# A change to a kernel

A Trainium2 kernel in raw Bass. Each change is traced through the code before it is run; then its result is given, and at the end why.

## The inputs

From the reference program:

~~~python
D_MODEL = 1024
BATCH = 1
SEQ = 1024
DEPTH = 1
DEC_BATCH = 8
DEC_SEQ = 1
PAST_LEN = 4096
PAGE_SIZE = 128
MEM_LEN = 256
CONV_CH = 512
CONV_WIDTH = 31
SWA_HEADS = 8
SWA_KV_HEADS = 2
SWA_GROUP = SWA_HEADS // SWA_KV_HEADS
SWA_HEAD_DIM = 64
WINDOW = 128
BLOCK = WINDOW
SWA_SCALE = SWA_HEAD_DIM ** -0.5
MEM_HEADS = 4
MEM_HEAD_DIM = 128
MEM_SCALE = MEM_HEAD_DIM ** -0.5
REL_BUCKETS = 32
REL_MAX_DIST = 128
PEER_HEADS = 8
PEER_N_KEYS = 128
PEER_N_EXPERTS = PEER_N_KEYS * PEER_N_KEYS
PEER_DK = 128
PEER_DK_HALF = PEER_DK // 2
PEER_TOPK = 16
PEER_BLOCK = 128
N_BRANCH = 3
EPS = 1e-6
NEG_INF = -1e30
W_GLU = 2 * CONV_CH
W_Q = SWA_HEADS * SWA_HEAD_DIM
W_KV = SWA_KV_HEADS * SWA_HEAD_DIM
W_QM = MEM_HEADS * MEM_HEAD_DIM
W_GATE = N_BRANCH * D_MODEL
IN_COLS = W_GLU + W_Q + 2 * W_KV + W_QM + W_GATE
IN_SPLITS = (W_GLU, W_GLU + W_Q, W_GLU + W_Q + W_KV, W_GLU + W_Q + 2 * W_KV, W_GLU + W_Q + 2 * W_KV + W_QM)
~~~

The reference program's inputs, by name, type and shape:

~~~text
x_prompt: float32 [1, 1024, 1024]
x_sample: float32 [8, 1, 1024]
cache_conv: float32 [1, 8, 30, 512]
cache_swa_k: float32 [1, 8, 128, 2, 64]
cache_swa_v: float32 [1, 8, 128, 2, 64]
cache_mem_k: float32 [1, 8, 256, 4, 128]
cache_mem_v: float32 [1, 8, 256, 4, 128]
mem_prompt: float32 [1, 256, 1024]
rel_bias_table: float32 [32, 8]
norm1_g: float32 [1, 1024]
w_in: float32 [1, 1024, 5376]
conv_dw_w: float32 [1, 31, 512]
conv_dw_b: float32 [1, 512]
conv_ln_g: float32 [1, 512]
conv_ln_b: float32 [1, 512]
w_conv_out: float32 [1, 512, 1024]
swa_sinks: float32 [1, 8]
w_swa_out: float32 [1, 512, 1024]
mem_norm_g: float32 [1, 1024]
w_mem_kv: float32 [1, 1024, 1024]
w_mem_out: float32 [1, 512, 1024]
w_out: float32 [1, 1024, 1024]
norm2_g: float32 [1, 1024]
peer_w_q: float32 [1, 1024, 1024]
peer_keys: float32 [1, 8, 2, 128, 64]
peer_w_down: float32 [1, 16384, 1024]
peer_w_up: float32 [1, 16384, 1024]
final_norm_g: float32 [1024]
~~~

## The kernel

This version passes the check below. Parts that the changes do not touch are left out, as marked.

~~~python
from contextlib import ExitStack
import concourse.bass as bass
from concourse import mybir
import math
import numpy as np
ALU = mybir.AluOpType
ACT = mybir.ActivationFunctionType
AX = mybir.AxisListType
F32 = mybir.dt.float32
U32 = mybir.dt.uint32
P = 128
D = 1024
SEQ = 1024
NB = 8
T = SEQ + NB
KD = D // P
NT = SEQ // P
# ... lines 18 to 26 left out
MSCALE = 128 ** -0.5
# ... lines 28 to 30 left out
HEADS = 8
TOPK = 16
SLOTS = HEADS * TOPK
NKEYS = 128
# ... lines 35 to 38 left out
DRING = 8
URING = 4
SEL_OPS = HEADS * 24 + 4
def build_kernel(nc, x_prompt, x_sample, xT, memT, w_chunks, w_gates, w_o, w_q, keysT, bias_tab, onehot, sinks_bc,
# ... lines 43 to 47 left out
    scratch_x1 = nc.dram_tensor("scratch_x1", (T, D), F32, kind="Internal").ap()
    scratch_xb = nc.dram_tensor("scratch_xb", (NB, D), F32, kind="Internal").ap()
# ... lines 50 to 52 left out
    with ExitStack() as ctx:
        arena = ctx.enter_context(nc.sbuf_tensor("arena", [P, 52100], F32))
        consts = ctx.enter_context(nc.sbuf_tensor("constants", [P, 1000], F32))
        psum = ctx.enter_context(nc.psum_tensor("psum", [P, 8, 512], F32))
        def sem(name):
            return ctx.enter_context(nc.semaphore(name))
        def at(offset, *shape):
            n = math.prod(shape)
            v = arena[:, offset:offset + n]
            names = "abcde"[:len(shape)]
            if len(shape) > 1:
                v = v.rearrange(f"p ({' '.join(names)}) -> p {' '.join(names)}",
                                **{n: s for n, s in zip(names, shape)})
            return v
        ident = consts[:, 0:128]
        ones = consts[:, 128:256]
        eps = consts[:, 256:257]
# ... lines 70 to 88 left out
        MG = 32768
# ... lines 90 to 94 left out
        def wait_loop(eng, sem, value):
            if isinstance(value, int) and value <= 0:
                return
            eng.wait_ge(sem, value)
            if not isinstance(value, int):
                eng.sem_inc(passed, 1)
        stores = sem("stores")
        n_stores = [0]
        def store(eng, dst, src):
            n_stores[0] += 16
            eng.dma_start(dst, src).then_inc(stores, 16)
# ... lines 106 to 125 left out
        with nc.Block() as block:
# ... lines 127 to 144 left out
            def _(pool):
                pool.memset(ident, 0.0).then_inc(initialised, 1)
                pool.memset(ones, 1.0).then_inc(initialised, 1)
                pool.memset(eps, EPS).then_inc(initialised, 1)
# ... lines 149 to 157 left out
            def _(act):
                act.wait_ge(initialised, 5)
                act.wait_ge(loads, 16 * 11)
                for k in range(2 * KD):
# ... lines 162 to 164 left out
                    act.activation(sq[:, k % 2, 0:src.shape[1]], src, ACT.Square).then_inc(squared, 1)
                act.wait_ge(summed, 2 * KD)
                act.activation(std.rearrange("p (g n) -> p g n", g=3), groups(0), ACT.Sqrt, bias=eps,
                               scale=1.0 / D).then_inc(std_ready, 1)
                act.activation(stdm, psum[:, 3, 0:MEM], ACT.Sqrt, bias=eps, scale=1.0 / D).then_inc(std_ready, 1)
# ... lines 170 to 197 left out
            def _(pe):
# ... lines 199 to 209 left out
                for i, (kind, c) in enumerate(CHUNKS):
# ... lines 211 to 215 left out
                    for k in range(KD):
                        if i == 0:
                            pe.wait_ge(h_ready, k + 1)
                        first, last = k == 0, k == KD - 1
# ... lines 220 to 248 left out
            def _(dve):
                n = [0]
                def link(ins):
                    n[0] += 1
                    ins.then_inc(dve1, 1)
# ... lines 254 to 256 left out
                for k in range(KD):
                    dve.scalar_tensor_tensor(out=hT[:, k, :], in0=hT[:, k, :], scalar=g1s[:, k:k + 1], in1=std,
                                             op0=ALU.mult, op1=ALU.mult).then_inc(h_ready, 1)
                link(dve.reciprocal(stdm, stdm))
                for k in range(KD):
                    dve.scalar_tensor_tensor(out=mT[:, k, :], in0=mT[:, k, :], scalar=gms[:, k:k + 1], in1=stdm,
                                             op0=ALU.mult, op1=ALU.mult).then_inc(h_ready, 1)
# ... lines 264 to 272 left out
                for c in range(NC):
                    acc = yT[:, c, 0:SEQ]
# ... lines 275 to 296 left out
        with nc.Block() as block:
# ... lines 298 to 316 left out
            def _(dve):
                for g in range(3):
                    dve.wait_ge(lsum, g + 1)
                    for c in range(NC):
                        y = yT[:, c, g * GC:(g + 1) * GC]
                        dve.scalar_tensor_tensor(out=y, in0=psum[:, g, 0:GC], scalar=-1.0 / CH, in1=y,
                                                 op0=ALU.mult, op1=ALU.add).then_inc(lcent, 1)
                dve.wait_ge(lcent, 3 * NC)
                for g in range(3):
                    dve.wait_ge(lstd, g + 1)
                    dve.reciprocal(lnstd[:, g, :], lnstd[:, g, :]).then_inc(lrec, 1)
                    dve.wait_ge(lrec, g + 1)
                    for c in range(NC):
                        y = yT[:, c, g * GC:(g + 1) * GC]
                        dve.tensor_tensor(y, y, lnstd[:, g, :], ALU.mult).then_inc(lnorm, 1)
            @block.scalar
            def _(act):
                for g in range(3):
                    for c in range(NC):
                        act.wait_ge(lcent, g * NC + c + 1)
                        act.activation(sq4[:, g, c, :], yT[:, c, g * GC:(g + 1) * GC], ACT.Square).then_inc(lsq, 1)
# ... lines 338 to 365 left out
        bias = at(MG, HEADS, 2 * P)
# ... lines 367 to 429 left out
        with nc.Block() as block:
# ... lines 431 to 458 left out
            def _(pool):
# ... lines 460 to 469 left out
                for c in range(NC):
# ... lines 471 to 473 left out
                    qmm_d = bass.AP(tensor=arena.ap().tensor if callable(arena.ap) else arena,
                                    offset=Q0 + 6408 + 33 * c * NB, ap=[[52100, P], [33, NB]])
# ... lines 476 to 586 left out
            def _(dve):
                n_ = [0]
                def link(ins):
                    n_[0] += 1
                    ins.then_inc(dve2, 1)
# ... lines 592 to 594 left out
                for s in range(NU + 1):
                    if s < NU:
# ... lines 597 to 602 left out
                        if kind == "swa":
                            bb = (bias if n else bias0)[:, 4 * hf:4 * hf + 4, :]
                            link(dve.scalar_tensor_tensor(out=prob[:, b], in0=S, scalar=SCALE, in1=bb,
                                                          op0=ALU.mult, op1=ALU.add))
                            link(dve.tensor_reduce(mx[:, b], prob[:, b], AX.X, ALU.max))
                            link(dve.tensor_tensor(mx[:, b], mx[:, b], sink[:, 4 * hf:4 * hf + 4], ALU.max))
                            link(dve.tensor_tensor(es[:, b], sink[:, 4 * hf:4 * hf + 4], mx[:, b], ALU.subtract))
                            dve.tensor_scalar(nm[:, b], mx[:, b], -1.0, None, ALU.mult).then_inc(pre_done, 1)
                        else:
                            link(dve.tensor_reduce(mx[:, b], S, AX.X, ALU.max))
                            dve.tensor_scalar(nm[:, b], mx[:, b], -MSCALE, None, ALU.mult).then_inc(pre_done, 1)
                    if s >= 1:
# ... lines 615 to 617 left out
                        if units[u][0] == "swa":
                            link(dve.tensor_tensor(rs[:, b], rs[:, b], es[:, b], ALU.add))
                        link(dve.reciprocal(rd[:, b], rs[:, b]))
                        dve.tensor_tensor(prob[:, b], prob[:, b],
                                          rd[:, b].unsqueeze(2).broadcast_to([P, 4, 2 * P]), ALU.mult)\
# ... lines 623 to 626 left out
                link(dve.scalar_tensor_tensor(out=sw, in0=psum[0:32, 0:2, 0:WIN + 1], scalar=SCALE,
                                              in1=bias_s[0:32], op0=ALU.mult, op1=ALU.add))
                link(dve.tensor_reduce(mxs[0:32], sw, AX.X, ALU.max))
                link(dve.tensor_tensor(mxs[0:32], mxs[0:32], sink_s[0:32], ALU.max))
                link(dve.tensor_tensor(ess[0:32], sink_s[0:32], mxs[0:32], ALU.subtract))
                dve.tensor_scalar(nms[0:32], mxs[0:32], -1.0, None, ALU.mult).then_inc(smax, 1)
                dve.wait_ge(kr_used, NB)
                link(dve.tensor_reduce(mxm[0:32], psum[0:32, 2, 0:MEM], AX.X, ALU.max))
                dve.tensor_scalar(nmm[0:32], mxm[0:32], -MSCALE, None, ALU.mult).then_inc(smax, 1)
                dve.wait_ge(sexp, 2)
                link(dve.tensor_tensor(rss[0:32], rss[0:32], ess[0:32], ALU.add))
                link(dve.reciprocal(rds[0:32], rss[0:32]))
                dve.tensor_tensor(sw, sw, rds[0:32].unsqueeze(2).broadcast_to([32, 2, WIN + 1]), ALU.mult)\
                   .then_inc(snorm, 1)
                link(dve.reciprocal(rdm[0:32], rsm[0:32]))
                dve.tensor_scalar(psm[0:32], psm[0:32], rdm[0:32], None, ALU.mult).then_inc(snorm, 1)
            @block.scalar
            def _(act):
# ... lines 645 to 654 left out
                act.activation(bias, turned_back, ACT.Copy).then_inc(bias_ready, 1)
                act.activation(bias0[:, :, P:2 * P], turned_back[:, :, P:2 * P], ACT.Copy).then_inc(bias_ready, 1)
                for s in range(NU + 2):
                    if s < NU:
# ... lines 659 to 664 left out
                        for i in range(4):
                            src = prob[:, b, i, :] if kind == "swa" else S[:, i, :]
                            ins = act.activation(prob[:, b, i, :], src, ACT.Exp, bias=nm[:, b, i:i + 1],
                                                 scale=1.0 if kind == "swa" else MSCALE,
                                                 accum_out=rs[:, b, i:i + 1])
                        ins.then_inc(exp_done, 1)
# ... lines 671 to 691 left out
                for j in range(2):
                    ins = act.activation(ps_[0:32, j, :], ps_[0:32, j, :], ACT.Exp, bias=nms[0:32, j:j + 1],
                                         accum_out=rss[0:32, j:j + 1])
                ins.then_inc(sexp, 1)
                act.wait_ge(smax, 2)
                act.activation(psm[0:32], psum[0:32, 2, 0:MEM], ACT.Exp, bias=nmm[0:32], scale=MSCALE,
                               accum_out=rsm[0:32]).then_inc(sexp, 1)
# ... lines 699 to 722 left out
        with nc.Block() as block:
# ... lines 724 to 754 left out
            def _(dve):
                n_add = 0
                for i, (m, br, g) in enumerate(pairs):
# ... lines 758 to 762 left out
                    dve.tensor_tensor(dst, gsig[:, i % 2, :], psum[:, 2 * (i % 4) + 1, 0:GC], ALU.mult)\
                       .then_inc(taken, 1)
                    if br:
                        dve.wait_ge(taken, i + 1)
                        dve.tensor_tensor(out, out, dst, ALU.add).then_inc(added, 1)
                        n_add += 1
        xb = at(0, NT, D)
        wq = at(8192, KD, D)
        keys = at(16384, HEADS, 2 * NKEYS)
        scur = at(18432, HEADS, 2, NKEYS)
        xcur = at(20480, D)
        x1cur = at(21504, D)
        gfb = at(22528, D)
        ybuf = at(23552, D)
# ... lines 777 to 785 left out
        sv = at(E1, HEADS, 2, TOPK)
        si = at(E1 + 256, HEADS, 2, TOPK).bitcast(U32)
        sif = at(E1 + 512, HEADS, 2, TOPK)
        best = at(E1 + 768, HEADS, TOPK)
        ci = at(E1 + 896, HEADS, TOPK).bitcast(U32)
        ij = at(E1 + 1024, HEADS, 2, TOPK).bitcast(U32)
        ijf = at(E1 + 1280, HEADS, 2, TOPK)
        pick = at(E1 + 1536, HEADS, 2, TOPK)
        idN = at(E1 + 1792, SLOTS).bitcast(U32)
        idD = at(E1 + 1920, SLOTS).bitcast(U32)
        idU = at(E1 + 2048, SLOTS).bitcast(U32)
        gateN = at(E1 + 2176, HEADS, TOPK)
        gateD = at(E1 + 2304, SLOTS)
        dots = at(E1 + 2432, SLOTS)
        coef = at(E1 + 2560, SLOTS)
        gel = at(E1 + 2688, SLOTS)
        diag = at(E1 + 2816, 4, P)
        xnext = at(E1 + 3328, D)
        assert E1 + 3328 + D <= MG
        wo = at(RG, KD, D)
        x1s = at(RG + 8192, D)
        xbs = at(RG + 9216, D)
        xin = at(21504, 2, D)
        g2b = at(23552, D)
        rowD = at(MG, DRING, D)
        rowU = at(MG + DRING * D, URING, D)
        R2 = NB * HEADS
        st2 = small[:, 320:352]
        st3 = small[:, 352:400]
        hsum, hrec = st3[:, 0:8], st3[:, 8:16]
        msq, mrec = st3[:, 16:17], st3[:, 17:18]
# ... lines 817 to 839 left out
        gD = [sem(f"down_rows_here{i}") for i in range(DRING)]
        gU = [sem(f"up_rows_here{i}") for i in range(URING)]
        dot_done = sem("dots_done")
# ... lines 843 to 847 left out
        diag_ready = sem("diagonal_ready")
        up_done = sem("up_products_done")
        x1_here = sem("x1_here")
        y_sum = sem("y_summed")
        y_sq = sem("y_squared")
        y_std = sem("y_std")
        y_rec = sem("y_reciprocal")
        y_ready = sem("y_ready")
        y_out = sem("y_out")
# ... lines 857 to 885 left out
        def select_head_keys(link, p, s2, svh, sih):
            dve = nc.vector
            for c in range(2):
                link(dve.max(svh[:, c, 0:8], s2[:, c, :]))
                link(dve.max_index(sih[:, c, 0:8], svh[:, c, 0:8], s2[:, c, :]))
                link(dve.match_replace(stmp[0:p, c, :], svh[:, c, 0:8], s2[:, c, :], LOW))
                link(dve.max(svh[:, c, 8:16], stmp[0:p, c, :]))
                link(dve.max_index(sih[:, c, 8:16], svh[:, c, 8:16], stmp[0:p, c, :]))
        def select_head_ids(link, p, svh, sih, sfh, bh, cih, ijh, ijfh, pk, idh):
            dve = nc.vector
            cd, c2 = cand[0:p], cand2[0:p]
            link(dve.tensor_tensor(cd, svh[:, 0, :].unsqueeze(2).broadcast_to([p, TOPK, TOPK]),
                                   svh[:, 1, :].unsqueeze(1).broadcast_to([p, TOPK, TOPK]), ALU.add))
            cf, cf2 = cd.rearrange("p i j -> p (i j)"), c2.rearrange("p i j -> p (i j)")
            link(dve.max(bh[:, 0:8], cf))
            link(dve.max_index(cih[:, 0:8], bh[:, 0:8], cf))
            link(dve.match_replace(cf2, bh[:, 0:8], cf, LOW))
            link(dve.max(bh[:, 8:16], cf2))
            link(dve.max_index(cih[:, 8:16], bh[:, 8:16], cf2))
            link(dve.tensor_scalar(ijh[:, 0, :], cih, 4, None, ALU.logical_shift_right))
            link(dve.tensor_scalar(ijh[:, 1, :], cih, 15, None, ALU.bitwise_and))
            link(dve.tensor_copy(ijfh, ijh))
            link(dve.tensor_copy(sfh, sih))
            o1, o2 = oneh[0:p], oneh2[0:p]
            full = [p, 2, TOPK, TOPK]
            link(dve.tensor_tensor(o1, iota16[0:p].unsqueeze(1).unsqueeze(1).broadcast_to(full),
                                   ijfh.unsqueeze(3).broadcast_to(full), ALU.is_equal))
            link(dve.tensor_tensor(o2, o1, sfh.unsqueeze(2).broadcast_to(full), ALU.mult))
            link(dve.tensor_reduce(pk, o2, AX.X, ALU.add))
            link(dve.scalar_tensor_tensor(out=idh, in0=pk[:, 0, :], scalar=float(NKEYS), in1=pk[:, 1, :],
                                          op0=ALU.mult, op1=ALU.add))
        def linker(dve, first):
            k = [0]
            def link(ins):
                k[0] += 1
                ins.then_inc(sel, 1)
# ... lines 922 to 924 left out
        def block_keys(link, h):
            select_head_keys(link, P, scur[:, h], sv[:, h], si[:, h])
        def block_ids(link, h):
            select_head_ids(link, P, sv[:, h], si[:, h], sif[:, h], best[:, h], ci[:, h], ij[:, h], ijf[:, h],
                            pick[:, h], idN[:, h * TOPK:(h + 1) * TOPK])
        def gates_shift(link):
            link(nc.vector.tensor_tensor(gateN, best, best[:, :, 0:1].broadcast_to(gate_full), ALU.subtract))
        def gates_norm(link):
            link(nc.vector.tensor_reduce(hsum, gateN, AX.X, ALU.add))
            link(nc.vector.reciprocal(hrec, hsum))
            link(nc.vector.tensor_tensor(gateN, gateN, hrec.unsqueeze(2).broadcast_to(gate_full), ALU.mult))
        with nc.Block() as block:
            @block.sync
            def _(sp):
                sp.dma_start(wo, w_o).then_inc(wo_here, 16)
                sp.dma_start(g2b, bass.AP(tensor=g2.tensor, offset=g2.offset, ap=[[0, P], [1, D]])).then_inc(wo_here, 16)
                for n in range(NT + 1):
# ... lines 942 to 953 left out
                    if 1 <= n:
                        sp.wait_ge(x1_done, n)
                        sp.dma_start(scratch_x1[(n - 1) * P:n * P, :], xin[:, (n - 1) % 2, :])\
                          .then_inc(x1_out[(n - 1) % 2], 16)
                sp.wait_ge(x1_done, NT + 1)
                sp.dma_start(scratch_x1[SEQ:T, :], x1s[0:NB, :]).then_inc(x1_out[0], 16)
                sp.wait_ge(xb_done, NT + 1)
                sp.dma_start(scratch_xb, xbs[0:NB, :]).then_inc(smp_out, 16)
# ... lines 962 to 991 left out
            def _(dve):
                link = linker(dve, 0)
                for n in range(NT + 1):
# ... lines 995 to 999 left out
                    dve.tensor_tensor(x1.rearrange("p (h n) -> p h n", h=2), x1.rearrange("p (h n) -> p h n", h=2),
                                      psum[0:r, 2 * (n % 2):2 * (n % 2) + 2, :], ALU.add).then_inc(x1_done, 1)
                    dve.wait_ge(x1_std, n + 1)
                    dve.reciprocal(st2[0:r, n:n + 1], st2[0:r, n:n + 1]).then_inc(x1_rec, 1)
                    dve.wait_ge(x1_rec, n + 1)
                    dve.scalar_tensor_tensor(out=dst, in0=x1, scalar=st2[0:r, n:n + 1], in1=g2b[0:r, :],
                                             op0=ALU.mult, op1=ALU.mult).then_inc(xb_done, 1)
# ... lines 1007 to 1017 left out
            def _(act):
                act.wait_ge(initialised, 5)
                for n in range(NT + 1):
# ... lines 1021 to 1025 left out
                    act.activation(dst, x1, ACT.Square, accum_out=s_).then_inc(x1_sq, 1)
                    act.wait_ge(x1_sq, n + 1)
                    act.activation(s_, s_, ACT.Sqrt, bias=eps[0:r], scale=1.0 / D).then_inc(x1_std, 1)
# ... lines 1029 to 1038 left out
        G0 = MG + (DRING + URING) * D
        HALF = SLOTS // 2
        ssc = at(G0, 2, NKEYS)
        ids_s = at(G0 + 256, TOPK).bitcast(U32)
        gate_s = at(G0 + 272, TOPK)
        idcols = at(G0 + 288, NB).bitcast(U32)
        gatecols, dcols, ccols, gcols = (at(G0 + 296 + 8 * i, NB) for i in range(4))
# ... lines 1046 to 1051 stand in the diff
        ss_here = sem("sample_scores_here")
        xbc_here = sem("sample_x_here")
        sel2 = sem("sample_select_step")
        sx = sem("sample_select_exp")
        lists_out = sem("sample_lists_out")
        lists_in = sem("sample_lists_in")
        SAMPLE_DOWN = (NT * SLOTS // DRING + 1) * 16
        SAMPLE_UP = SAMPLE_DOWN + 16
        sdot = sem("sample_dots")
# ... lines 1061 to 1066 stand in the diff
        systd = sem("sample_y_std")
        AT_SUM, AT_COEF2, AT_OUT = 1, 8, 12
        AT_KEYS = {16 + 10 * h: h for h in range(HEADS)}
# ... lines 1070 to 1075 stand in the diff
                for it in range(3):
                    body(it)
                with eng.Fori(3, NT - 1) as it:
                    body(it)
                body(NT - 1)
                body(NT)
            def kind(it):
                if not isinstance(it, int):
# ... lines 1084 to 1086 left out
            def _(pool):
                def step(it):
                    down, up, _, _, _ = kind(it)
                    last = isinstance(it, int) and it == NT
                    for j in range(SLOTS):
                        if j == AT_LISTS2 and up:
                            wait_loop(pool, up_done, (it - 1) * SLOTS)
                            wait_loop(pool, dot_done, it * SLOTS)
                            pool.tensor_copy(idU[:, HALF:], idD[:, HALF:]).then_inc(ids_ready, 1)
                            wait_loop(pool, ids_ready, it * 4)
                            wait_loop(pool, sel, (it + 1) * SEL_OPS if not last else NT * SEL_OPS)
                            pool.tensor_copy(idD[:, HALF:], idN[:, HALF:]).then_inc(ids_ready, 1)
                            wait_loop(pool, ids_ready, it * 4 + 1)
                        if j == AT_LISTS1 and down:
                            wait_loop(pool, dot_done, it * SLOTS + HALF)
                            if up:
                                wait_loop(pool, up_done, (it - 1) * SLOTS + HALF)
                            pool.tensor_copy(idU[:, :HALF], idD[:, :HALF]).then_inc(ids_ready, 1)
                            wait_loop(pool, ids_ready, it * 4 + 2)
                            if kind(it)[2]:
                                wait_loop(pool, sel, (it + 1) * SEL_OPS + 24 * HEADS // 2)
# ... lines 1108 to 1114 stand in the diff
                        if down:
                            wait_loop(pool, dot_done, it * SLOTS + j - DRING + 1)
# ... lines 1117 to 1129 stand in the diff
                                                        bass.IndirectOffsetOnAxis(ap=idcols[:, b:b + 1], axis=0))\
                                    .then_inc(gD[b], 16)
                pool.memset(cmask, 0.0).then_inc(smask, 1)
                pool.wait_ge(ids_ready, 1)
                steps(step, pool)
# ... lines 1135 to 1141 stand in the diff
                                      x1cur.rearrange("p (h n) -> p h n", h=2), psum[:, 0:2, :], ALU.add)\
                       .then_inc(y_sum, 1)
                def norm_out(it):
                    wait_loop(dve, y_std, it - 1)
                    dve.reciprocal(mrec, msq).then_inc(y_rec, 1)
                    wait_loop(dve, y_rec, it - 1)
                    dve.scalar_tensor_tensor(out=ybuf, in0=ybuf, scalar=mrec, in1=gfb, op0=ALU.mult,
                                             op1=ALU.mult).then_inc(y_ready, 1)
                def second_half(it):
                    wait_loop(dve, gelu2, it)
                    dve.tensor_tensor(coef[:, HALF:], gel[:, HALF:], gateD[:, HALF:], ALU.mult).then_inc(coef2, 1)
                    wait_loop(dve, coef2, it)
                    if kind(it)[0]:
                        dve.tensor_copy(gateD, gateN.rearrange("p h k -> p (h k)")).then_inc(gates_moved, 1)
# ... lines 1156 to 1161 stand in the diff
                        if j == AT_SUM and write:
                            sum_up(it)
                        if j == AT_COEF2 and up:
                            second_half(it)
                        if j == AT_OUT and write:
                            norm_out(it)
                        if select and j in AT_KEYS:
                            if AT_KEYS[j] == 0:
                                wait_loop(dve, sc_copied, it + 2)
                            block_keys(link, AT_KEYS[j])
                        if select and j in AT_IDS:
                            if AT_IDS[j] == 0 and up:
                                wait_loop(dve, ids_ready, it * 4 - 1)
                            if AT_IDS[j] == HEADS // 2:
                                wait_loop(dve, ids_ready, it * 4 + 1)
                            block_ids(link, AT_IDS[j])
                        if j == AT_COEF1:
                            wait_loop(dve, gelu1, it + 1)
                            wait_loop(dve, gates_moved, it + 1)
                            dve.tensor_tensor(coef[:, :HALF], gel[:, :HALF], gateD[:, :HALF], ALU.mult)\
                               .then_inc(coef1, 1)
                        if select and j == AT_GATES:
                            gates_shift(link)
# ... lines 1185 to 1238 stand in the diff
            def _(act):
                def squares(it):
                    wait_loop(act, y_sum, it - 1)
                    act.activation(x1cur, ybuf, ACT.Square, accum_out=msq).then_inc(y_sq, 1)
                    wait_loop(act, y_sq, it - 1)
                    act.activation(msq, msq, ACT.Sqrt, bias=eps, scale=1.0 / D).then_inc(y_std, 1)
                def step(it):
                    down, up, select, score, write = kind(it)
                    if score is None:
# ... lines 1248 to 1253 stand in the diff
                        copy_xT(act, P)
                        act.wait_ge(pq_done, 2)
                        copy_q(act, P)
                        act.wait_ge(sc_done, 2)
                        copy_scores(act, scur_heads, P)
                    for j in range(SLOTS):
                        if j == 2 and score and not samples:
                            act.activation(xnext, xb[:, bass.ds(it + 2, 1), :].rearrange("p a d -> p (a d)"),
                                           ACT.Copy).then_inc(xnext_ready, 1)
                        if j == 4 and up:
                            wait_loop(act, dot_done, it * SLOTS)
# ... lines 1265 to 1274 left out
                        if j == 70 and down:
                            wait_loop(act, dot_done, it * SLOTS + HALF)
# ... lines 1277 to 1280 left out
                            wait_loop(act, sc_done, it + 3)
                            wait_loop(act, sel, (it + 1) * SEL_OPS + KEYS_READ)
                            copy_scores(act, scs if samples else scur_heads, r)
# ... lines 1284 to 1293 stand in the diff
                            if j == 0:
# ... lines 1295 to 1301 stand in the diff
                        wait_loop(act, dot_done, (it + 1) * SLOTS)
                        act.activation(xcur, xb[:, bass.ds(it + 1, 1), :].rearrange("p a d -> p (a d)"),
                                       ACT.Copy).then_inc(xcur_here, 1)
                it_scores = [True]
                for it in range(3):
                    step(it)
                with act.Fori(3, NT - 2) as it:
                    step(it)
                for it in range(NT - 2, NT + 1):
                    step(it)
                act.wait_ge(sy, 1)
                act.activation(ysq[0:NB], ys[0:NB], ACT.Square, accum_out=msq[0:NB]).then_inc(sysq, 1)
                act.wait_ge(sysq, 1)
                act.activation(msq[0:NB], msq[0:NB], ACT.Sqrt, bias=eps[0:NB], scale=1.0 / D).then_inc(systd, 1)
                act.wait_ge(sy, 2)
                squares(NT + 1)
            @block.tensor
            def _(pe):
                def step(it):
                    down, up, _, score, _ = kind(it)
                    if score is None:
                        score = True
                    last = isinstance(it, int) and it == NT
                    samples = isinstance(it, int) and it + 2 == NT
                    r = NB if samples else P
                    if isinstance(it, int) and it == 0:
                        turn_x(pe, xb[:, 1, :], P)
                        pe.wait_ge(xT_copied, 2)
                        for h in range(HEADS):
                            query_head(pe, h, P)
                        pe.wait_ge(pq_copied, 2)
                        score_keys(pe, P)
                    for j in range(SLOTS):
                        if score and j == 8:
                            if not samples:
                                wait_loop(pe, xnext_ready, it + 1)
                            wait_loop(pe, sc_copied, it + 2)
                            turn_x(pe, xbs[0:NB, :] if samples else xnext, r)
                        if score and 18 <= j < 50 and j % 4 == 2:
                            if j == 18:
                                wait_loop(pe, xT_copied, it + 3)
                            query_head(pe, (j - 18) // 4, r)
# ... lines 1344 to 1350 stand in the diff
                                for h in range(2):
                                    mm = pe.matmul(psum[0:NB, 2 + h, :], cmask[:, b, :],
                                                   rowD[:, b, h * 512:(h + 1) * 512], start=(b == 0),
                                                   stop=(b == NB - 1))
                                mm.then_inc(sup, 1)
# ... lines 1356 to 1367 stand in the diff
                with pe.Fori(3, NT - 2) as it:
                    step(it)
                for it in range(NT - 2, NT + 1):
# ... lines 1371 to 1400 stand in the diff
                  .then_inc(lists_out, 16)
                sp.wait_ge(lists_out, 32)
# ... lines 1403 to 1411 stand in the diff
            def _(sp):
                sp.wait_ge(stores, n_stores[0])
_NAMES = ["x_prompt", "x_sample", "xT", "memT", "w_chunks", "w_gates", "w_o", "w_q", "keysT", "bias_tab", "onehot",
          "sinks_bc", "sinks_s", "g1", "gm", "g2", "gf", "conv_w", "conv_b", "ln_g", "ln_b", "cacheT", "cache_conv",
          "cache_k", "cache_v", "cache_kT", "memkT", "cache_mv", "w_down", "w_up"]
_OUTS = [((SEQ, D), (1, SEQ, D)), ((NB, D), (NB, 1, D)), ((HALO, CH), (1, 1, HALO, CH)),
# ... lines 1418 to 1431 left out
def lay_out(x_prompt, x_sample, cache_conv, cache_swa_k, cache_swa_v, cache_mem_k, cache_mem_v, mem_prompt,
# ... lines 1433 to 1454 left out
    for m in range(KD):
        for br in range(3):
            g = slices(w[:, gate0 + br * D + m * P:gate0 + br * D + (m + 1) * P])
# ... lines 1458 to 1496 left out
~~~

## The check

Each version is built for the chip and then run in the instruction-level simulator with its race detector on. The run must end, and the outputs must be finite and agree with the reference within bounds. A version can fail by a data race, a semaphore race, a deadlock, NaN or inf, wrong values, a read of memory that it has not written, or a refusal by the build. The simulator fills memory that was never written with NaN and refuses most reads of bytes that still belong to an earlier tile.

## Change 1, to the kernel above

~~~diff
--- before.py
+++ after.py
@@ -1046,6 +1046,7 @@
         cmask = at(G0 + 328, NB, NB)
         ys = at(G0 + 1024, D)
         ysq = at(G0 + 2048, D)
+        acc = at(G0 + 4096, D)
         x1keep = at(G0 + 3072, D)
         xbc = at(0, NB, D)
         scs = at(G0 + 1024, HEADS, 2 * NKEYS)
@@ -1061,6 +1062,7 @@
         sgel = sem("sample_gelu")
         scoef = sem("sample_coefficients")
         smask = sem("sample_mask")
+        up_dve = sem("up_products_of_dve")
         sup = sem("sample_up")
         sy = sem("sample_y")
         sysq = sem("sample_y_squared")
@@ -1070,6 +1072,17 @@
         AT_IDS = {21 + 10 * h: h for h in range(HEADS)}
         AT_COEF1, AT_GATES, AT_GATES_NORM = 74, 98, 112
         AT_LISTS2, AT_LISTS1 = 24, 96
+        FIRST_LAST = (NT - 1) * SLOTS
+        def on_dve(it, j):
+            return isinstance(it, int) and it == NT and j % URING == URING - 1
+        def wait_row_used(eng, it, j):
+            if isinstance(it, int) and it == NT and j >= URING:
+                if on_dve(it, j):
+                    eng.wait_ge(up_dve, j // URING)
+                else:
+                    eng.wait_ge(up_done, FIRST_LAST + (j // URING - 1) * (URING - 1) + j % URING + 1)
+            else:
+                wait_loop(eng, up_done, (it - 1) * SLOTS + j - URING + 1)
         KEYS_READ = 24 * (HEADS - 1) + 10
         with nc.Block() as block:
             def steps(body, eng):
@@ -1108,7 +1121,7 @@
                             pool.tensor_copy(idD[:, :HALF], idN[:, :HALF]).then_inc(ids_ready, 1)
                             wait_loop(pool, ids_ready, it * 4 + 3)
                         if up:
-                            wait_loop(pool, up_done, (it - 1) * SLOTS + j - URING + 1)
+                            wait_row_used(pool, it, j)
                             pool.indirect_dma_start(rowU[:, j % URING, :], None, w_up,
                                                     bass.IndirectOffsetOnAxis(ap=idU[:, j:j + 1], axis=0))\
                                 .then_inc(gU[j % URING], 16)
@@ -1117,13 +1130,13 @@
                             pool.indirect_dma_start(rowD[:, j % DRING, :], None, w_down,
                                                     bass.IndirectOffsetOnAxis(ap=idD[:, j:j + 1], axis=0))\
                                 .then_inc(gD[j % DRING], 16)
-                        if last and j == 32:
+                        if last and j == 8:
                             pool.wait_ge(lists_in, 32)
                             for b in range(NB):
                                 pool.indirect_dma_start(rowD[:, b, :], None, w_down,
                                                         bass.IndirectOffsetOnAxis(ap=idcols[:, b:b + 1], axis=0))\
                                     .then_inc(gD[b], 16)
-                        if last and j == 56:
+                        if last and j == 28:
                             for b in range(NB):
                                 pool.wait_ge(sdot, b + 1)
                                 pool.indirect_dma_start(rowD[:, b, :], None, w_up,
@@ -1135,7 +1148,7 @@
             @block.vector
             def _(dve):
                 def sum_up(it):
-                    wait_loop(dve, up_done, (it - 1) * SLOTS)
+                    wait_loop(dve, up_done, (it - 1) * SLOTS if not isinstance(it, int) or it <= NT else NT * SLOTS - SLOTS // URING)
                     wait_loop(dve, x1_here, (it - 1) * 16)
                     wait_loop(dve, y_out, (it - 2) * 16)
                     dve.tensor_tensor(ybuf.rearrange("p (h n) -> p h n", h=2),
@@ -1156,6 +1169,7 @@
                 def step(it):
                     down, up, select, _, write = kind(it)
                     link = linker(dve, (it + 1) * SEL_OPS) if select else None
+                    samples_chosen = isinstance(it, int) and it + 1 == NT
                     if not down:
                         return
                     for j in range(SLOTS):
@@ -1185,54 +1199,76 @@
                         if select and j == AT_GATES_NORM:
                             wait_loop(dve, sel_exp, it + 2)
                             gates_norm(link)
+                        if samples_chosen and j == 40:
+                            dve.wait_ge(ss_here, 32)
+                            select_head_keys(link2, R2, ssc[0:R2], sv[0:R2, 0], si[0:R2, 0])
+                        if samples_chosen and j == 50:
+                            select_head_ids(link2, R2, sv[0:R2, 0], si[0:R2, 0], sif[0:R2, 0], best[0:R2, 0],
+                                            ci[0:R2, 0], ij[0:R2, 0], ijf[0:R2, 0], pick[0:R2, 0], ids_s[0:R2])
+                            link2(dve.tensor_scalar(gg, best[0:R2, 0, :], best[0:R2, 0, 0:1], None, ALU.subtract))
+                        if samples_chosen and j == 96:
+                            dve.wait_ge(sx, 1)
+                            link2(dve.tensor_reduce(hsum[0:R2, 0:1], gg, AX.X, ALU.add))
+                            link2(dve.reciprocal(hrec[0:R2, 0:1], hsum[0:R2, 0:1]))
+                            link2(dve.tensor_scalar(gg, gg, hrec[0:R2, 0:1], None, ALU.mult))
                         if j == 0:
                             wait_loop(dve, xcur_here, it + 1)
                         wait_loop(dve, gD[j % DRING], (it * (SLOTS // DRING) + j // DRING + 1) * 16)
                         dve.tensor_tensor_reduce(rowD[:, j % DRING, :], rowD[:, j % DRING, :], xcur, 1.0, 0.0,
                                                  ALU.mult, ALU.add, dots[:, j:j + 1]).then_inc(dot_done, 1)
+                k = [0]
+                def link2(ins):
+                    k[0] += 1
+                    ins.then_inc(sel2, 1)
+                    dve.wait_ge(sel2, k[0])
+                gg = gate_s[0:R2]
                 dve.wait_ge(gf_here, 16)
                 dve.wait_ge(gates_moved, 1)
                 steps(step, dve)
                 sum_up(NT)
                 second_half(NT)
                 norm_out(NT)
-                k = [0]
-                def link2(ins):
-                    k[0] += 1
-                    ins.then_inc(sel2, 1)
-                    dve.wait_ge(sel2, k[0])
-                dve.wait_ge(ss_here, 32)
-                select_head_keys(link2, R2, ssc[0:R2], sv[0:R2, 0], si[0:R2, 0])
-                select_head_ids(link2, R2, sv[0:R2, 0], si[0:R2, 0], sif[0:R2, 0], best[0:R2, 0], ci[0:R2, 0],
-                                ij[0:R2, 0], ijf[0:R2, 0], pick[0:R2, 0], ids_s[0:R2])
-                gg = gate_s[0:R2]
-                link2(dve.tensor_scalar(gg, best[0:R2, 0, :], best[0:R2, 0, 0:1], None, ALU.subtract))
-                dve.wait_ge(sx, 1)
-                link2(dve.tensor_reduce(hsum[0:R2, 0:1], gg, AX.X, ALU.add))
-                link2(dve.reciprocal(hrec[0:R2, 0:1], hsum[0:R2, 0:1]))
-                link2(dve.tensor_scalar(gg, gg, hrec[0:R2, 0:1], None, ALU.mult))
-                dve.wait_ge(xbc_here, 16 * NB)
-                for b in range(NB):
-                    dve.wait_ge(gD[b], SAMPLE_DOWN)
-                    dve.tensor_tensor_reduce(rowD[:, b, :], rowD[:, b, :], xbc[:, b, :], 1.0, 0.0, ALU.mult,
-                                             ALU.add, dcols[:, b:b + 1]).then_inc(sdot, 1)
-                dve.wait_ge(sgel, 1)
-                dve.wait_ge(lists_in, 32)
-                dve.tensor_tensor(ccols, gcols, gatecols, ALU.mult).then_inc(scoef, 1)
-                dve.wait_ge(scoef, 1)
-                dve.wait_ge(smask, 1)
-                for b in range(NB):
-                    dve.tensor_copy(cmask[:, b, b:b + 1], ccols[:, b:b + 1]).then_inc(smask, 1)
-                dve.wait_ge(sup, NB)
-                dve.tensor_tensor(ys[0:NB].rearrange("p (h n) -> p h n", h=2),
-                                  x1keep[0:NB].rearrange("p (h n) -> p h n", h=2), psum[0:NB, 2:4, :], ALU.add)\
-                   .then_inc(sy, 1)
-                dve.wait_ge(systd, 1)
-                dve.reciprocal(mrec[0:NB, ], msq[0:NB]).then_inc(sy, 1)
-                dve.wait_ge(sy, 2)
-                dve.scalar_tensor_tensor(out=ys[0:NB], in0=ys[0:NB], scalar=mrec[0:NB], in1=gfb[0:NB], op0=ALU.mult,
-                                         op1=ALU.mult).then_inc(sy, 1)
+                for j in range(URING - 1, SLOTS, URING):
+                    q = j // URING
+                    dve.wait_ge(gU[URING - 1], ((NT - 1) * (SLOTS // URING) + q + 1) * 16)
+                    row = rowU[:, URING - 1, :]
+                    if q == 0:
+                        dve.tensor_scalar(acc, row, coef[:, j:j + 1], None, ALU.mult).then_inc(up_dve, 1)
+                    else:
+                        dve.wait_ge(up_dve, q)
+                        dve.scalar_tensor_tensor(out=acc, in0=row, scalar=coef[:, j:j + 1], in1=acc, op0=ALU.mult,
+                                                 op1=ALU.add).then_inc(up_dve, 1)
+                    if q == 4:
+                        dve.wait_ge(xbc_here, 16 * NB)
+                    if 4 <= q < 8:
+                        for b in (2 * q - 8, 2 * q - 7):
+                            dve.wait_ge(gD[b], SAMPLE_DOWN)
+                            dve.tensor_tensor_reduce(rowD[:, b, :], rowD[:, b, :], xbc[:, b, :], 1.0, 0.0, ALU.mult,
+                                                     ALU.add, dcols[:, b:b + 1]).then_inc(sdot, 1)
+                    if q == 12:
+                        dve.wait_ge(sgel, 1)
+                        dve.wait_ge(lists_in, 32)
+                        dve.tensor_tensor(ccols, gcols, gatecols, ALU.mult).then_inc(scoef, 1)
+                        dve.wait_ge(scoef, 1)
+                        dve.wait_ge(smask, 1)
+                        for b in range(NB):
+                            dve.tensor_copy(cmask[:, b, b:b + 1], ccols[:, b:b + 1]).then_inc(smask, 1)
+                    if q == 22:
+                        dve.wait_ge(sup, NB)
+                        dve.tensor_tensor(ys[0:NB].rearrange("p (h n) -> p h n", h=2),
+                                          x1keep[0:NB].rearrange("p (h n) -> p h n", h=2), psum[0:NB, 2:4, :],
+                                          ALU.add).then_inc(sy, 1)
+                    if q == 26:
+                        dve.wait_ge(systd, 1)
+                        dve.reciprocal(mrec[0:NB, ], msq[0:NB]).then_inc(sy, 1)
+                        dve.wait_ge(sy, 2)
+                        dve.scalar_tensor_tensor(out=ys[0:NB], in0=ys[0:NB], scalar=mrec[0:NB], in1=gfb[0:NB],
+                                                 op0=ALU.mult, op1=ALU.mult).then_inc(sy, 1)
                 dve.wait_ge(sy, 3)
+                dve.wait_ge(up_dve, SLOTS // URING)
+                dve.wait_ge(x1_here, NT * 16)
+                dve.tensor_tensor(x1cur, x1cur, acc, ALU.add).then_inc(up_dve, 1)
+                dve.wait_ge(up_dve, SLOTS // URING + 1)
                 sum_up(NT + 1)
                 norm_out(NT + 1)
             @block.scalar
@@ -1248,6 +1284,7 @@
                         score = it_scores[0]
                     last = isinstance(it, int) and it == NT
                     samples = isinstance(it, int) and it + 2 == NT
+                    samples_chosen = isinstance(it, int) and it + 1 == NT
                     r = NB if samples else P
                     if isinstance(it, int) and it == 0:
                         act.wait_ge(xT_done, 2)
@@ -1284,10 +1321,10 @@
                         if j == 106 and select:
                             wait_loop(act, sel, (it + 2) * SEL_OPS - 3)
                             act.activation(gateN, gateN, ACT.Exp).then_inc(sel_exp, 1)
-                        if last and j == 16:
+                        if samples_chosen and j == 86:
                             act.wait_ge(sel2, 25)
                             act.activation(gate_s[0:R2], gate_s[0:R2], ACT.Exp).then_inc(sx, 1)
-                        if last and j == 60:
+                        if last and j == 40:
                             act.wait_ge(sdot, NB)
                             act.activation(gcols, dcols, ACT.Gelu).then_inc(sgel, 1)
                         if up:
@@ -1295,7 +1332,9 @@
                                 wait_loop(act, coef1, it)
                             if j == HALF:
                                 wait_loop(act, coef2, it)
-                            wait_loop(act, up_done, (it - 1) * SLOTS + j - 3)
+                            if on_dve(it, j):
+                                continue
+                            wait_row_used(act, it, j)
                             act.activation(diag[:, j % 4, :], ident, ACT.Copy, scale=coef[:, j:j + 1])\
                                .then_inc(diag_ready, 1)
                     if select:
@@ -1344,7 +1383,7 @@
                         if score and j == 62:
                             wait_loop(pe, pq_copied, it + 3)
                             score_keys(pe, r)
-                        if last and j == 100:
+                        if last and j == 64:
                             pe.wait_ge(smask, NB + 1)
                             for b in range(NB):
                                 pe.wait_ge(gD[b], SAMPLE_UP)
@@ -1356,12 +1395,17 @@
                         if up:
                             if j == 0:
                                 wait_loop(pe, y_sum, it - 1)
+                            if on_dve(it, j):
+                                continue
                             wait_loop(pe, gU[j % URING], ((it - 1) * (SLOTS // URING) + j // URING + 1) * 16)
-                            wait_loop(pe, diag_ready, (it - 1) * SLOTS + j + 1)
+                            if last:
+                                pe.wait_ge(diag_ready, FIRST_LAST + j // URING * (URING - 1) + j % URING + 1)
+                            else:
+                                wait_loop(pe, diag_ready, (it - 1) * SLOTS + j + 1)
                             for h in range(2):
                                 mm = pe.matmul(psum[:, h, :], diag[:, j % 4, :],
                                                rowU[:, j % URING, h * 512:(h + 1) * 512],
-                                               start=(j == 0), stop=(j == SLOTS - 1))
+                                               start=(j == 0), stop=(j == (SLOTS - 2 if last else SLOTS - 1)))
                             mm.then_inc(up_done, 1)
                 for it in range(3):
                     step(it)
@@ -1371,30 +1415,30 @@
                     step(it)
             @block.sync
             def _(sp):
+                def fetch_x1(it):
+                    wait_loop(sp, y_std, it - 2)
+                    sp.dma_start(x1cur, scratch_x1[bass.ds((it - 2) * P, P), :]).then_inc(x1_here, 16)
+                def write_block(it):
+                    wait_loop(sp, y_ready, it - 1)
+                    sp.dma_start(y_prompt[bass.ds((it - 2) * P, P), :], ybuf).then_inc(y_out, 16)
                 def step(it):
                     if not kind(it)[4]:
                         return
-                    wait_loop(sp, y_std, it - 2)
-                    sp.dma_start(x1cur, scratch_x1[bass.ds((it - 2) * P, P), :]).then_inc(x1_here, 16)
-                    wait_loop(sp, y_ready, it - 1)
-                    sp.dma_start(y_prompt[bass.ds((it - 2) * P, P), :], ybuf).then_inc(y_out, 16)
+                    fetch_x1(it)
+                    write_block(it)
                 sp.dma_start(gfb, bass.AP(tensor=gf.tensor, offset=gf.offset, ap=[[0, P], [1, D]])).then_inc(gf_here, 16)
                 sp.dma_start(x1keep[0:NB], scratch_x1[SEQ:T, :]).then_inc(ss_here, 16)
                 for it in range(3):
                     step(it)
                 with sp.Fori(3, NT - 1) as it:
                     step(it)
-                step(NT - 1)
                 sp.wait_ge(sc_copied, NT + 1)
                 sp.dma_start(scratch_sc.rearrange("(b h) n -> b (h n)", h=HEADS),
                              scs[0:NB].rearrange("p h n -> p (h n)")).then_inc(smp_out, 16)
                 sp.wait_ge(smp_out, 32)
                 sp.dma_start(ssc[0:R2], scratch_sc.rearrange("r (c n) -> r c n", c=2)).then_inc(ss_here, 16)
-                sp.wait_ge(dot_done, NT * SLOTS)
-                for b in range(NB):
-                    sp.dma_start(xbc[:, b, :], bass.AP(tensor=scratch_xb.tensor, offset=b * D, ap=[[0, P], [1, D]]))\
-                      .then_inc(xbc_here, 16)
-                step(NT)
+                step(NT - 1)
+                fetch_x1(NT)
                 sp.wait_ge(sel2, 24 + 4)
                 sp.dma_start(scratch_ids.rearrange("b (h k) -> (b h) k", h=HEADS), ids_s[0:R2]).then_inc(lists_out, 16)
                 sp.dma_start(scratch_gate.rearrange("b (h k) -> (b h) k", h=HEADS), gate_s[0:R2])\
@@ -1403,9 +1447,15 @@
                 with nc.allow_non_contiguous_dma("a list of 1024 words, turned"):
                     sp.dma_start(idcols, scratch_ids.rearrange("b s -> s b")).then_inc(lists_in, 16)
                     sp.dma_start(gatecols, scratch_gate.rearrange("b s -> s b")).then_inc(lists_in, 16)
+                sp.wait_ge(dot_done, NT * SLOTS)
+                for b in range(NB):
+                    sp.dma_start(xbc[:, b, :], bass.AP(tensor=scratch_xb.tensor, offset=b * D, ap=[[0, P], [1, D]]))\
+                      .then_inc(xbc_here, 16)
+                write_block(NT)
+                fetch_x1(NT + 1)
                 sp.wait_ge(sy, 3)
                 store(sp, y_sample, ys[0:NB, :])
-                step(NT + 1)
+                write_block(NT + 1)
                 sp.wait_ge(y_out, 16 * NT)
         with nc.Block() as block:
             @block.sync
~~~

### Trace

1. The diff, in order.
 - `acc = at(G0 + 4096, D)`: new SBUF view.
 - `up_dve`: new semaphore.
 - `FIRST_LAST`, `on_dve`, `wait_row_used`: in pass `it == NT`, up slots with `j % 4 == 3` move from PE to DVE.
 - Pool: row wait replaced; sample gather of `w_down` moves from j = 32 to 8, of `w_up` from 56 to 28.
 - `sum_up`: new count for `it = NT + 1`.
 - DVE `step`: sample selection moves into pass NT-1, at j = 40, 50, 96.
 - DVE tail: loop over q accumulates into `acc`; sample dots, coefficients, sum and norm are placed at q = 4..7, 12, 22, 26.
 - ACT: sample exp moves to pass 7 j = 86, gelu to j = 40; DVE slots are skipped.
 - PE: sample matmuls at j = 64; DVE slots are skipped; `diag_ready` count and `stop` change.
 - SP: x1 fetch and block write are split and reordered around lists and `xbc`.

2. Space and lifetime of `acc`. G0 = 32768 + 12·1024 = 45056, so `acc` is words 49152..50175, under 52100. `x1keep` ends at 49152, so the two only touch. The placement of `small` and `RG` is left out, so an overlap with them cannot be tested. The first access to `acc` is the q = 0 `tensor_scalar` write, before any read. The earlier `acc = yT[...]` is local to its own function.

3. Counts of `up_done`. Passes 1..7 give 7·128 = 896. Pass 8 gives 96 on PE, in total 992. `NT * SLOTS - SLOTS // URING` = 1024 - 32 = 992, which agrees. In `wait_row_used` with it = 8:
 - j = 0: 893, the count after slot 124 of pass 7. Right.
 - j = 4: 896 + 0 + 0 + 1 = 897, slot 0 done. Right.
 - j = 7: `up_dve` ≥ 1, slot 3 done on DVE. Right.
 - j = 126: 896 + 30·3 + 3 = 989; slot 122 has rank 30·3 + 3 = 93. Right.
 PE's `diag_ready` at slot 4: 896 + 3 + 1 = 900, and ACT has made the diagonals 0, 1, 2, 4. Right. `stop` at slot 126 is the last PE slot.

4. DVE reads `coef[:, 3]` in the tail. Who orders that after the write at `AT_COEF1` of pass 7? ACT waits `coef1` ≥ 8 at j = 0 of pass 8 and reaches its j = 4 `dot_done` wait later. The line that raises `gelu2` is left out; `second_half(NT)` waits for it, and if it stands in that j == 4 block the chain closes. The second half is closed by `wait_loop(dve, coef2, it)`.

5. Selection in pass 7. Keys: 2·5 = 10 links. Ids: 1 + 5 + 2 + 2 + 4 = 14. The shift makes 25, which ACT waits for at j = 86; three more make 28, which SP waits for. DVE at j = 96 waits `sx`, raised by ACT at slot 86. ACT there needs `up_done` 768 + 83, so PE slot 82, so Pool's row 82, so `dot_done` 896 + 82 - 7 = 971. DVE before j = 96 has issued 896 + 96 dots. No cycle.
 `ss_here` ≥ 32 at j = 40: SP needs `sc_copied` 9, raised in ACT's pass 6, and its own two DMAs. `x1_here` for pass 7 comes behind those in SP's order and depends on nothing in DVE's pass 7. No cycle.

6. Pool's gather at j = 8 writes `rowD[:, b, :]`, which the last eight dots of pass 7 use. The old place came after the `dot_done` wait at j = 24; the new one comes before it. Is the write ordered? Pool has by then passed `wait_row_used` for j = 8, which is `up_done` ≥ 896 + 3 + 0 + 1 = 900, PE slot 4. That slot needs ACT's diagonal 4, made after ACT's `if j == 4 and up: wait_loop(act, dot_done, it * SLOTS)` = 1024. The dots are complete. Closed.
 `lists_in` ≥ 32 comes from SP after `sel2` 28 and `lists_out`; before it SP has `write_block(7)` (`y_ready` 6) and `fetch_x1(8)` (`y_std` 6), both made without Pool's pass 8. Reachable.

7. `xbc` overlays `xb`. SP waits `dot_done` 1024 first, which implies that `xcur` was copied for block 7. Those loads do not depend on Pool's j = 28.

8. Pool's gather at j = 28:
 `if last and j == 28:` / `for b in range(NB):` / `pool.wait_ge(sdot, b + 1)`.
 It stands after the up DMA of slot 28 and before the bodies of j = 29, 30, 31. The `sdot` increments come from DVE's tail:
 `for j in range(URING - 1, SLOTS, URING): q = j // URING`, first `dve.wait_ge(gU[URING - 1], ((NT - 1) * (SLOTS // URING) + q + 1) * 16)`, and later in the same trip `if 4 <= q < 8: for b in (2 * q - 8, 2 * q - 7)`.
 By hand:
 - q = 0, j = 3: wait 225·16; slot 3 is issued by Pool at j = 3. Passes.
 - q = 4, j = 19: b = 0, 1; `sdot` 2.
 - q = 5, j = 23: b = 2, 3; `sdot` 4.
 - q = 6, j = 27: b = 4, 5; `sdot` 6. Slot 27 was issued before Pool's j = 28.
 - q = 7, j = 31: b = 6, 7; needs `gU[3]` ≥ (224 + 8)·16 = 3712.

9. Can `gU[3]` reach 3712 while Pool stands in the j = 28 block? Passes 1..7 give 7·32 = 224 DMAs on ring 3. Pass 8 before j = 28 gives slots 3, 7, 11, 15, 19, 23, 27, which is 7. Total 231·16 = 3696. The missing DMA is slot 31, later on Pool's own instruction stream. The Trainium skill's DMA page says that a semaphore wait happens on the issuing sequencer before dispatch, so the blocked `wait_ge` holds back slot 31.

10. Does anything else raise `sdot` or `gU[3]`? `sdot` is raised only by DVE's `tensor_tensor_reduce` in the tail. The sample gathers raise `gD[b]`, not `gU`. So Pool passes b = 0..5 (`sdot` 6), then waits for 7 at b = 6; DVE at q = 7 waits for slot 31. Each waits on the other for ever, on every schedule.

11. The rest of the kernel stops behind this. ACT waits `sdot` 8 at j = 40, PE has no row 29, and SP reaches `sy` ≥ 3 and stays. The remaining placements, q = 12 (slot 51), q = 22 (slot 91) and q = 26 (slot 107), stand against ACT's j = 40 and PE's j = 64. ACT's gelu comes before the slot 51 trip's needs, and `smask` 9 at q = 12 comes before PE j = 64. They would close, but are not reached.

12. Weighing. The printed lines show no race met earlier; the riskiest one, `rowD` at j = 8, is ordered through `up_done` 900. The cycle between Pool's `sdot` ≥ 7 at j = 28 and DVE's `gU[3]` ≥ 3712 at q = 7 is certain and independent of timing. The forecast is that the run hangs in the last pass.

Verdict before the run: it deadlocks (chance of passing: 3 in 100).

### Result

The version deadlocked.

~~~text
DeadlockException: Deadlock detected!
simulate(): machine quiescent with 17 timeline(s) still parked — deadlock:
  core 0 I-10994: parked on SemWait { wait: SyncWait { sync_type: semaphore, id: 236, ant_name: Some("sample_dots"), wait_mode: sem_ge_imm, wait_value: Some(7), wait_reg: None }, receive_overhead_ns: 8 }
  core 0 I-15250: parked on SemWait { wait: SyncWait { sync_type: semaphore, id: 213, ant_name: Some("up_rows_here3"), wait_mode: sem_ge_imm, wait_value: Some(3712), wait_reg: None }, receive_overhead_ns: 11 }
  core 0 I-17260: parked on SemWait { wait: SyncWait { sync_type: semaphore, id: 221, ant_name: Some("up_products_done"), wait_mode: sem_ge_imm, wait_value: Some(919), wait_reg: None }, receive_overhead_ns: 8 }
[cut]
~~~

## Trying a fix

Steps 8 to 10: 7 on sample_dots is Pool, 3712 on up_rows_here3 DVE; 919 is ACT's j = 33. The shown message is cut. The same slip, against step 11: q = 26 needs systd after ACT's j = 126, yet Pool's slot 115 needs up_dve 28.

~~~diff
--- before.py
+++ after.py
@@ -1137,5 +1137,5 @@
                                                         bass.IndirectOffsetOnAxis(ap=idcols[:, b:b + 1], axis=0))\
                                     .then_inc(gD[b], 16)
-                        if last and j == 28:
+                        if last and j == 32:
                             for b in range(NB):
                                 pool.wait_ge(sdot, b + 1)
@@ -1259,5 +1259,5 @@
                                           x1keep[0:NB].rearrange("p (h n) -> p h n", h=2), psum[0:NB, 2:4, :],
                                           ALU.add).then_inc(sy, 1)
-                    if q == 26:
+                    if q == 30:
                         dve.wait_ge(systd, 1)
                         dve.reciprocal(mrec[0:NB, ], msq[0:NB]).then_inc(sy, 1)
~~~

At j = 32 Pool has issued slot 31, so q = 7 can raise sdot to 8. At q = 30 Pool's row 122 no longer waits on the DVE: slot 123 needs up_dve 30, slot 127 needs 31, both raised before the new block. ACT then leaves its pass and raises systd. No count or space total moves. The unseen placement near acc and any race in the tail remain as risks. Chance of passing: 82 in 100.

The patched version passed the check.

The pass confirms the two moves together; neither hunk ran alone, the second deadlock was never seen in a run, and nothing ran on a chip. The patch cures the fault. It gives up part of the overlap: the sample's norm leaves trip q = 26. ACT's `systd` lines could perhaps enter its last pass instead.

## Why change 1 failed

The rule comes from the code: an engine's later instructions cannot release its own earlier wait, so nothing that a wait rests on, directly or through the waits of other engines, may stand behind that wait on the same engine. The same rule covers `systd`, by the code alone. Waits hold on a chip too, so it would hang.

Before the change, DVE's tail had no wait on `gU`, and there was no `up_dve` for Pool's up rows to wait on.

The trace in hindsight. Steps 8 to 10 decided it.

Step 11 is false twice. "They would close" overlooks q = 26: DVE inside that trip has made 27 products, so Pool stops at slot 115, and PE and ACT cannot finish the pass. The patched version places this work at q = 30, when 31 products are made. "ACT waits `sdot` 8 at j = 40" is not where ACT stood: the `up_done` wait is 896 + 7·3 + 1 + 1, which is j = 33.

Step 5 is off in its counts, though not in its conclusion. ACT's exp at j = 86 stands before the `up_done` wait of that slot, so it needs only the wait of j = 85, 768 + 82, which is PE slot 81. Pool issues row 81 before its down wait of j = 81, so the last `dot_done` wait before it is that of j = 80, 896 + 80 - 7 = 969, still below 896 + 96.

Step 4 rested on left-out lines for `gelu2`, and step 2 on the left-out placement of `small` and `RG`. The passing run reports no fault at either.

To carry over. When work that feeds another queue is interleaved into a loop that consumes that queue's DMAs, find for each wait the last trip that must have run, and check that the DMA it needs can be issued without anything that stands behind that wait, at every such placement and not only the first.
